# A change to a kernel

A Trainium2 kernel in Tile. Each change is traced through the code before it is run; then its result is given, and at the end why.

## The inputs

From the reference program:

~~~python
D_MODEL = 2048
BATCH = 1
SEQ = 256
DEPTH = 1
D_SSM = D_MODEL // 2
D_ATTN = D_MODEL // 2
D_MIX = D_SSM + D_ATTN
SSM_GROUP = 16
N_SSM_GROUPS = D_SSM // SSM_GROUP
SSM_STATE = 64
DT_MIN = 1e-3
DT_MAX = 1e-1
HEAD_DIM = 128
N_HEADS = D_ATTN // HEAD_DIM
N_KV = 2
HPG = N_HEADS // N_KV
CMP_LEN = 32
CMP_STRIDE = 16
CMP_HIDDEN = 256
SLC_LEN = 64
SLC_TOPK = 16
WINDOW = 512
Q_BLOCK = 128
N_BRANCH = 3
N_BUCKETS = 32
MAX_DISTANCE = 1024
PEER_HEADS = 8
PEER_NKEYS = 128
PEER_EXPERTS = PEER_NKEYS * PEER_NKEYS
PEER_DKEY = 256
PEER_TOPK = 16
PEER_CHUNK = 128
KV_COLS = N_BRANCH * 2 * N_KV * HEAD_DIM
GATE_COLS = N_BRANCH * N_HEADS
D_IN = D_SSM + D_ATTN + KV_COLS + GATE_COLS
N_ADA = 6
EPS = 1e-6
NEG = -1e30
FORCED = 1e6
_first_inputs = first_inputs
_narrow_inputs = first_inputs
CHUNK = 64
D_A = 768
K_A = 31
POOL_WINDOWS = (2, 4, 8, 16)
N_POOL_GROUPS = 4
POOL_GROUP = 128
D_B = N_POOL_GROUPS * POOL_GROUP
D_C = 768
K_C = 3
D_IN_2 = 2 * D_A + D_B + 3 * D_C
def setup_inputs(seed=0):
    out = dict(first_inputs(seed))
    for name, value in second_inputs(seed + 1).items():
        if name != "x":
            out[name + "_2"] = value
    return out
def setup_inputs(seed=0):
    import zlib
    import numpy as np
    out = dict(_drawn_inputs(seed))
    spreads = {}
    factors = {}
    for name, (base, spread) in spreads.items():
        noise = np.random.default_rng([zlib.crc32(name.encode()), seed]).standard_normal(out[name].shape)
        drawn = base * np.exp(spread * noise) if base else spread * noise
        out[name] = __import__('jax').numpy.asarray(drawn.astype(out[name].dtype))
    for name, factor in factors.items():
        out[name] = (out[name] * factor).astype(out[name].dtype)
    return out
~~~

## The kernel

This version passes the check below. Parts that the changes do not touch are left out, as marked.

~~~python
from collections import deque
from contextlib import ExitStack
import concourse.bass as bass
from concourse import mybir
F32 = mybir.dt.float32
F32R = mybir.dt.float32r
BF16 = mybir.dt.bfloat16
I32 = mybir.dt.int32
U32 = mybir.dt.uint32
AF = mybir.ActivationFunctionType
OP = mybir.AluOpType
AX = mybir.AxisListType
PSUM = bass.MemoryType.PSUM
DRAM = bass.MemoryType.DRAM
L = 256
D = 2048
KD = 16
EPS = 1e-6
NEG = -1e30
LOG2E = 1.4426950408889634
LN2_HI = 0.693359375
LN2_LO = -2.12194440e-4
MAGIC = 12582912.0
GE = 8
PE_ADA = [4, 5, 6, 7, 0, 1, 2, 3, 8, 9, 10, 11]
DVE_ADA = list(range(48, 96))
NRAW, NW, NADR, NGT = 4, 3, 2, 18
GATE_COST = 3.6
SLOW = ([1] * 9, [0] * 4, [0] * 6 + [1] * 2, [2] * 4, [1] * 16)
PEER_PUMP, MIX_PUMP = (2.6, 3.6, 3.6), (1.8, 1.8, 2.0, 1.8)
VEC = {}
_at = 0
for _name, _n in (
    ("b_ada", 96), ("norm1", 16), ("norm2", 16), ("beta", 16), ("b_glu", 8), ("final", 16),
    ("g_mix", 16), ("b_gate", 48), ("b_glu2", 12), ("w_dw_a", 186), ("b_dw_a", 6), ("ln_g", 6),
    ("ln_b", 6), ("pool_scale", 4), ("w_dw_c", 18), ("g_mlp", 16), ("g_final", 16),
    ("pe_k", 32), ("pe_v", 32), ("ssm_d", 32),
):
    VEC[_name] = (_at, _n)
    _at += _n
NVEC = _at
CON = {}
_at = 0
for _name, _n in (
    ("ident", 128), ("iota", 128), ("valid", 30), ("decay", 64), ("invcnt", 64), ("rows32", 32),
    ("spread", 128), ("shift", 512), ("flip", 128), ("onehot", 384), ("fan", 256),
):
    CON[_name] = (_at, _n)
    _at += _n
NCON, NCON2 = CON["spread"][0], CON["flip"][0]
def program(tc, I, out):
    nc = tc.nc
    V, S, G, T = nc.vector, nc.scalar, nc.gpsimd, nc.tensor
    with ExitStack() as top:
        body(top, tc, nc, V, S, G, T, I, out)
def body(top, tc, nc, V, S, G, T, I, out):
    def pool(name, space=None, stack=top):
        kw = {} if space is None else {"space": space}
        if space != DRAM:
            kw["reuse_waits"] = "tile"
        return stack.enter_context(tc.tile_pool(name=name, bufs=1, **kw))
    cp = pool("cp")
    wp = pool("wp")
    hp = pool("hp")
    start_stack = ExitStack()
    banks = [start_stack.enter_context(tc.tile_pool(name="ps0", bufs=1, space=PSUM, reuse_waits="tile"))]
    dr = pool("dr", DRAM)
    uid = [0]
    def tl(p, shape, dt=F32, tag=None, bufs=1):
        uid[0] += 1
        return p.tile(shape, dt, name=f"{tag}_{uid[0]}", tag=tag, bufs=bufs)
    def mm_bank():
        return tl(banks[0], [128, 512], F32, "mm", 3)
    def aux_bank():
        return tl(banks[0], [128, 512], F32, "aux", 3 if len(banks) > 1 else 2)
    def acc_bank():
        return tl(banks[0], [128, 512], F32, "acc", 2)
    par = tl(cp, [128, 3, 32], F32, "par")
    nc.sync.dma_start(par, I["ssm_par"])
    con = tl(cp, [128, NCON], F32, "con")
    nc.sync.dma_start(con, I["con"][:, :NCON])
    vec = tl(cp, [128, NVEC], F32, "vec")
    nc.sync.dma_start(vec, I["vec"])
    def C(name):
        a, n = CON[name]
        return con[:, a:a + n]
    def VC(name):
        a, n = VEC[name]
        return vec[:, a:a + n]
    ident = C("ident")
    ones = tl(cp, [128, 128], F32, "ones")
    V.memset(ones, 1.0)
    todo = deque()
    fill = deque()
    purse = [0.0]
    slow = deque()
    def pump(us=2.8, nslow=1):
        if fill:
            fill.popleft()()
        purse[0] = min(purse[0] + us, 6.0)
        while todo and purse[0] > 0:
            cost, fn = todo.popleft()
            with tc.issue_after(last_split[0]):
                fn()
            purse[0] -= cost
        for _ in range(nslow):
            if slow:
                slow.popleft()()
    def flush(queue):
        while queue:
            fn = queue.popleft()
            (fn[1] if queue is todo else fn)()
    last_load, last_split = [None], [None]
    def ins_of(i):
        return getattr(i, "ins", i)
    def load_behind(dst, src):
        if last_load[0] is None:
            nc.sync.dma_start(dst, src)
        else:
            with tc.issue_after(ins_of(last_load[0])):
                nc.sync.dma_start(dst, src)
    def load_half(src):
        r = tl(wp, [128, 1024], F32, "raw", NRAW)
        last_load[0] = nc.sync.dma_start(r, src)
        wh = tl(wp, [128, 1024], F32R, "wh", NW)
        wl = tl(wp, [128, 1024], F32R, "wl", NW)
        S.activation(wh, r, AF.Copy)
        last_split[0] = ins_of(V.tensor_tensor(wl, r, wh.bitcast(F32), op=OP.subtract))
        return wh, wl
    def load_w(src):
        return [load_half(src[:, i * 1024:(i + 1) * 1024]) for i in range(2)]
    adp = [None]
    def big_raw():
        return tl(adp[0][0], [128, 2048], F32, "adr", adp[0][1])
    def block(halves, b):
        wh, wl = halves[b // 8]
        o = (b % 8) * 128
        return wh[:, o:o + 128], wl[:, o:o + 128]
    def mm3(p, w, x, st, sp):
        T.matmul(p, w[0], x[0], start=st, stop=False)
        T.matmul(p, w[0], x[1], start=False, stop=False)
        T.matmul(p, w[1], x[0], start=False, stop=sp)
    class Pair:
        def __init__(self, p, n, tag, bufs):
            self.h = [tl(p, [128, 8, L], F32R, tag, bufs) for _ in range((n + 7) // 8)]
            self.l = [tl(p, [128, 8, L], F32R, tag, bufs) for _ in range((n + 7) // 8)]
        def __getitem__(self, k):
            return self.h[k // 8][:, k % 8], self.l[k // 8][:, k % 8]
    def split(dst, src, eng=None):
        S.activation(dst[0], src, AF.Copy)
        V.tensor_tensor(dst[1], src, dst[0].bitcast(F32), op=OP.subtract)
    def gemm_tile(halves, blocks, x, ks=None):
        p = mm_bank()[:, :L]
        ks = list(range(len(blocks))) if ks is None else ks
        for i, (b, k) in enumerate(zip(blocks, ks)):
            mm3(p, block(halves, b), x[k], i == 0, i == len(blocks) - 1)
        return p
    def row_sum(acc):
        p = aux_bank()[:, :L]
        T.matmul(p, ones, acc, start=True, stop=True)
        return p
    def token_sum(acc):
        p = aux_bank()[:, :2]
        for i in range(2):
            T.matmul(p[:, i:i + 1], acc[:, 128 * i:128 * i + 128], ones[:, 0:1], start=True, stop=True)
        return p
    def small():
        return tl(cp, [128, 2], F32, "nsm", 12)
    def rsqrt_tok(m):
        y, t = small(), small()
        S.activation(y, m, AF.Sqrt)
        V.reciprocal(y, y)
        V.tensor_tensor(t, y, y, op=OP.mult)
        V.tensor_tensor(t, t, m, op=OP.mult)
        V.tensor_scalar(t, t, -0.5, 1.5, op0=OP.mult, op1=OP.add)
        V.tensor_tensor(y, y, t, op=OP.mult)
        return y
    def rstd_tok(p, n):
        m = small()
        V.tensor_scalar(m, p, 1.0 / n, EPS, op0=OP.mult, op1=OP.add)
        return rsqrt_tok(m)
    def spread_tok(y, turned=False):
        dg = tl(cp, [128, 2, 128], F32, "diag", 1)
        V.tensor_tensor(dg, ident.unsqueeze(1).to_broadcast([128, 2, 128]), y.unsqueeze(2).to_broadcast([128, 2, 128]),
                        op=OP.mult)
        p = aux_bank()[:, :L]
        T.matmul(p.rearrange("p (c j) -> p j c", j=4) if turned else p, ones, dg.rearrange("p i t -> p (i t)"),
                 start=True, stop=True)
        r = tl(cp, [128, L], F32, "nrm", 3)
        S.activation(r, p, AF.Copy)
        return r
    def rstd_of(acc, n, turned=False):
        return spread_tok(rstd_tok(token_sum(acc), n), turned)
    class SumSq:
        def __init__(self, scp):
            self.acc = tl(scp, [128, L], F32, "ssq", 2)
            self.scp = scp
            self.n = 0
        def add(self, src, scale=1.0, eng=V):
            if self.n == 0:
                S.activation(self.acc, src, AF.Square, scale=scale)
            else:
                t = tl(self.scp, [128, L], F32, "sqt", 2)
                S.activation(t, src, AF.Square, scale=scale)
                eng.tensor_tensor(self.acc, self.acc, t, op=OP.add)
            self.n += 1
    def scaled_pair(dst, src, gain, rstd, shift, scp):
        t = tl(scp, [128, L], F32, "hft", 2)
        V.scalar_tensor_tensor(t, src, gain, rstd, op0=OP.mult, op1=OP.mult)
        S.activation(dst[0], t, AF.Identity, bias=shift)
        V.scalar_tensor_tensor(dst[1], t, shift, dst[0].bitcast(F32), op0=OP.add, op1=OP.subtract)
    def gained(dst, src, gain):
        S.activation(dst[0], src, AF.Copy, scale=gain)
        V.scalar_tensor_tensor(dst[1], src, gain, dst[0].bitcast(F32), op0=OP.mult, op1=OP.subtract)
    b1 = ExitStack()
# ... lines 216 to 219 left out
    def xtile():
        return tl(cp, [128, 8, L], F32, "b8", 3)
    craw = tl(cp, [128, 16], F32, "craw")
    nc.sync.dma_start(craw, I["c_fm"])
    csig = tl(cp, [128, 16], F32, "csig")
    S.activation(csig, craw, AF.Sigmoid)
# ... lines 226 to 230 left out
    def early_raw():
        n = turn[0] = turn[0] + 1
        if n % 4 == 3:
            return [xtile().rearrange("p a b -> p (a b)")]
        if n % 4 == 0:
            return [tl(kp, [128, 1024], F32, "t4", 2) for _ in range(2)]
        return [big_raw()]
    def ada_parts(b, early=False):
# ... lines 239 to 257 left out
        return [lambda c=c: part(c) for c in range(4)]
    def ada_block(b, early=True):
        for fn in ada_parts(b, early):
            fn()
    def cb_make():
        cb = xtile().rearrange("p a b -> p (a b)")
        nc.sync.dma_start(cb, I["c"].to_broadcast([128, D]))
        sg = big_raw()
        S.activation(sg, cb, AF.Sigmoid)
        V.tensor_tensor(cb, cb, sg, op=OP.mult)
        return cb
    def ada_tile(j):
        raw = big_raw()
        load_behind(raw, I["w_ada_dve"][DVE_ADA.index(j)])
        V.scalar_tensor_tensor(raw, raw, 1.0, cb, op0=OP.mult, op1=OP.mult, accum_out=ada[:, j:j + 1])
    xs = [xtile() for _ in range(2)]
# ... lines 274 to 303 left out
        for i, (wh, wl) in enumerate(halves):
# ... lines 305 to 322 left out
    def smx(n, dt=F32):
        return tl(sp_, [128, n], dt, f"sm{n}", {32: 24, 64: 8, 96: 16}[n])
    def sm():
        return smx(32)
    lr, li, ld = par[:, 0], par[:, 1], par[:, 2]
    def tt(o, a, b, op):
        V.tensor_tensor(o, a, b, op=op)
        return o
    def expo(x, n_=32):
        def sm(dt=F32):
            return smx(n_, dt)
        t = sm()
        V.tensor_scalar(t, x, -87.0, 88.0, op0=OP.max, op1=OP.min)
        n = sm()
        V.tensor_scalar(n, t, LOG2E, MAGIC, op0=OP.mult, op1=OP.add)
# ... lines 338 to 345 left out
        V.tensor_scalar(n, n, 127.0, 8388608.0, op0=OP.add, op1=OP.mult)
        ni = sm(I32)
        V.tensor_copy(ni, n)
        V.scalar_tensor_tensor(q, q, 1.0, ni.bitcast(F32), op0=OP.add, op1=OP.mult)
        return q
    def sincos(x, n_):
        def sm(dt=F32):
            return smx(n_, dt)
        n = sm()
        V.tensor_scalar(n, x, 0.6366197723675814, MAGIC, op0=OP.mult, op1=OP.add)
# ... lines 356 to 363 left out
        V.tensor_single_scalar(q1, q, 1, op=OP.bitwise_and)
        q2 = sm(I32)
        V.tensor_scalar(q2, q, 1, 1, op0=OP.arith_shift_right, op1=OP.bitwise_and)
        qx = sm(I32)
        V.tensor_tensor(qx, q1, q2, op=OP.bitwise_xor)
# ... lines 369 to 374 left out
        V.scalar_tensor_tensor(s, s, 1.0, r, op0=OP.add, op1=OP.mult)
# ... lines 376 to 380 left out
        V.tensor_scalar(c, c, 1.0, None, op0=OP.add)
# ... lines 382 to 395 left out
    def cmul(ore, oim, are, aim, bre, bim, t1, t2, minus=None, eng=V):
        eng.tensor_tensor(t1, are, bre, op=OP.mult)
        eng.tensor_tensor(t2, aim, bim, op=OP.mult)
        eng.tensor_tensor(ore, t1, t2, op=OP.subtract)
        eng.tensor_tensor(t1, are if minus is None else minus, bim, op=OP.mult)
        eng.tensor_tensor(t2, aim, bre, op=OP.mult)
        eng.tensor_tensor(oim, t1, t2, op=OP.add if minus is None else OP.subtract)
    def ssm_params():
# ... lines 404 to 421 left out
        t1, t2 = sm(), sm()
# ... lines 423 to 445 left out
        for lev in range(2):
            P_ = ph[:, lev]
# ... lines 448 to 487 left out
        pw = aux_bank().rearrange("p (r x) -> p r x", r=2)
        T.matmul(pw.rearrange("p r x -> p (r x)"), spread[0:8], w8.rearrange("p r x -> p (r x)"), start=True, stop=True)
        t1, t2 = (tl(pt_, [128, L], F32, "pt", 2) for _ in range(2))
        cmul(bop[:, 0], bop[:, 1], pw[:, 0], pw[:, 1], bw[:, 0], bw[:, 1], t1, t2)
        def a_(r):
            return apow[:, r, :, q0:q0 + 4].rearrange("p k i -> p i k").unsqueeze(3).to_broadcast([128, 4, 5, 16])
        def c_(r):
            return cst[:, r].unsqueeze(2).to_broadcast([128, 4, 5, 16])
# ... lines 496 to 498 left out
        def w_(r):
            return wt[:, 3, r, q0:q0 + 4].unsqueeze(2).to_broadcast([128, 4, 16])
# ... lines 501 to 508 left out
    FULL = list(range(16))
    z8 = xtile()
# ... lines 511 to 513 left out
    def t1k():
        return tl(sp_, [128, L], F32, "t1", 9)
    def by_row(d, q):
        return d[q].rearrange("j h i c -> (h i) j c")
    def ssm_store_u(t, p):
        u = t1k().rearrange("p (j c) -> p j c", j=4)
        S.activation(u, p.rearrange("p (c j) -> p j c", j=4), AF.Copy)
        for q in range(2):
            nc.scalar.dma_start(by_row(udr[t], q), u[64 * q:64 * q + 64])
        nc.gpsimd.dma_start(bias[:, t], udr[t].rearrange("q j h i c -> (q j h) (i c)"))
# ... lines 524 to 552 left out
        def ph_(lev, r):
            p = ph[:, lev, r, q0:q0 + 4]
            return (p.unsqueeze(2) if lev == 0 else p.unsqueeze(3)).to_broadcast([128, 4, 8, 8])
        def v8(x):
            return x.rearrange("p (i a b) -> p i a b", i=4, a=8)
# ... lines 558 to 573 left out
        st = sts[t % len(sts)]
        def c63(x):
            return x.rearrange("p (i c) -> p i c", i=4)[:, :, 0:63]
# ... lines 577 to 587 left out
        up, kop, cop, st = mid.pop(t)
        py = aux_bank()[:, :L].rearrange("p (i c) -> p i c", i=4)
# ... lines 590 to 650 left out
    def compress(s):
        got = {}
        def part(c):
# ... lines 654 to 687 left out
            else:
                q = aux_bank()[:, :256].rearrange("p (g d) -> p g d", g=2)
                for g in range(2):
                    for m in range(2):
                        T.matmul(q[:, g], hid[:, m, 128 * g:128 * g + 128], w2[:, 1, m], start=(m == 0), stop=(m == 1))
                S.activation(vc, q, AF.Copy)
        return [lambda c=c: part(c) for c in range(4)]
    fill.extend(compress(0) + compress(1))
    gate = tl(ap_, [128, 2, 32], F32, "gate")
    p = aux_bank()[:, :64].rearrange("p (i g) -> p i g", i=2)
    for i in range(2):
        T.transpose(p[:, i], gsig[:, i * 128:(i + 1) * 128], ident[:32, :32])
    V.tensor_copy(gate, p)
    def relative():
        rb = tl(ap_, [33, 8], F32, "rb")
        V.memset(rb, NEG)
        nc.sync.dma_start(rb[0:32], I["rel_bias"])
        p = aux_bank()[:8, :384]
        T.matmul(p, rb, con2[:33, 128:512], start=True, stop=True)
        rv = tl(ap_, [8, 384], F32, "rv")
        V.tensor_copy(rv, p)
        rdr = tl(dr, [8, 384], F32, "rdr")
        nc.sync.dma_start(rdr, rv)
        for hh in range(8):
            hk = tl(ap_, [128, L], F32, "t1", 8)
            nc.sync.dma_start(hk, bass.AP(tensor=rdr.tensor, offset=rdr.offset + hh * 384, ap=[[1, 128], [1, L]]))
            p = aux_bank()[:, :L]
            T.matmul(p, con2[:, 0:128], hk, start=True, stop=True)
            S.activation(bias[:, hh], p, AF.Copy)
    vsw = tl(ap_, [128, 2, 512], F32, "vsw")
    for f in range(4):
        vt = tl(ap_, [128, L], F32, "t1", 8)
        S.activation(vt, gemm_tile(load_w(win[17 + f]), FULL, h1), AF.Copy)
        p = aux_bank()[:, :L].rearrange("p (i d) -> p i d", i=2)
        for i in range(2):
            T.transpose(p[:, i], vt[:, 128 * i:128 * i + 128], ident)
# ... lines 724 to 730 left out
    def q_tile(f):
        qy[f] = tl(ap_, [128, L], F32, "qy", 11)
        S.activation(qy[f], gemm_tile(load_w(win[9 + f]), FULL, h1), AF.Copy, scale=128.0 ** -0.5)
        pump(0, SLOW[2][f])
    def compressed(g):
        p2 = aux_bank()[:, :256].rearrange("p (i t) -> p i t", i=2)
        for i in range(2):
            nk = 7 if i == 0 else 15
            p = aux_bank()[:, :64].rearrange("p (h n) -> p h n", h=4)
            for hd in range(4):
                T.matmul(p[:, hd, :15], qy[4 * g + hd][:, i * 128:(i + 1) * 128], kc[:, g, 0:15], start=True, stop=True)
            lc = tl(ap_, [128, 4, 16], F32, "lc", 2)
            lv = lc[:, :, :nk]
            V.tensor_tensor(lv, p[:, :, :nk], bias[:, 4 * g:4 * g + 4, 31 + 128 * (1 - i):256:16], op=OP.add)
            mx = tl(ap_, [128, 4], F32, "mx8", 4)
            V.tensor_reduce(mx, lv, axis=AX.X, op=OP.max)
            V.tensor_tensor(lv, lv, mx.unsqueeze(2).to_broadcast([128, 4, nk]), op=OP.subtract)
            S.activation(lv, lv, AF.Exp)
            sm4 = tl(ap_, [128, 4], F32, "mx8", 4)
# ... lines 750 to 753 left out
            G.memset(pc, 0.0)
            V.tensor_tensor(lv, lv, C("valid")[:, 15 * i:15 * i + nk].unsqueeze(1).to_broadcast([128, 4, nk]), op=OP.mult)
            V.tensor_tensor(pc[:, :, :nk], lv, sm4.unsqueeze(2).to_broadcast([128, 4, nk]), op=OP.mult)
            T.transpose(p2[:, i], pc.rearrange("p h n -> p (h n)"), ident)
        S.activation(ptc[:, g].rearrange("p (i t) -> p i t", i=2), p2, AF.Copy)
# ... lines 759 to 761 left out
    def attend_a(hd):
        soft[hd] = []
        for i in range(2):
            n = 128 * (i + 1)
            p = aux_bank()[:, :2 * n].rearrange("p (b s) -> p b s", b=2)
            T.matmul(p, qy[hd][:, i * 128:(i + 1) * 128], ksw[:, hd // 4, :, :n], start=True, stop=True)
            lg = tl(ap_, [128, 2, n], F32, f"lg{i}", 3)
            bsl = bias[:, hd, 128 * (1 - i):256]
            V.tensor_tensor(lg, p, bsl.unsqueeze(1).to_broadcast([128, 2, n]), op=OP.add)
            mx = tl(ap_, [128, 2], F32, "mx2", 8)
            V.tensor_reduce(mx, lg, axis=AX.X, op=OP.max, negate=True)
            sm2 = tl(ap_, [128, 2], F32, "mx2", 8)
            for b in range(2):
# ... lines 775 to 777 left out
            for b in range(2):
                S.activation(lg[:, b], lg[:, b], AF.Copy, scale=sm2[:, b:b + 1])
            soft[hd].append(lg)
    def attend_b(hd):
        g = hd // 4
        pts = []
        for i, lg in enumerate(soft.pop(hd)):
            pt = aux_bank()[:, :256 * (i + 1)].rearrange("p (b s t) -> p b s t", b=2, t=128)
            for b in range(2):
                for s in range(i + 1):
                    T.transpose(pt[:, b, s], lg[:, b, s * 128:(s + 1) * 128], ident)
            pts_ = tl(ap_, [128, 2, i + 1, 128], F32, f"pts{i}", 2)
            S.activation(pts_, pt, AF.Copy)
            pts.append(pts_)
        po = acc_bank()[:, :L]
        r = 32 * (hd % 4)
        T.matmul(po, vc[r:r + 32, g], ptc[r:r + 32, g], start=True, stop=False)
        for i in range(2):
            for b in range(2):
                for s in range(i + 1):
                    T.matmul(po[:, i * 128:(i + 1) * 128], vsw[:, s, b * 256 + g * 128:b * 256 + g * 128 + 128],
                             pts[i][:, b, s], start=False, stop=(i == 1 and b == 1 and s == 1))
        ss_a.add(po)
        mixed[8 + hd] = tl(ap_, [128, L], F32R, "qy", 11), ql[hd // 4][:, hd % 4]
        gained(mixed[8 + hd], po, VC("beta")[:, 8 + hd:9 + hd])
    q_tile(0)
    q_tile(1)
# ... lines 805 to 814 left out
    compressed(1)
    zp = Pair(hp, 8, "hp", 4)
    for t in range(8):
        split(zp[t], z8[:, t])
    ss_s = SumSq(norm)
    zm = Pair(hp, 8, "hp", 4)
    for c in range(4):
        hv = load_w(I["w_glu"][c])
        for f in range(2):
# ... lines 824 to 827 left out
            o = tl(ap_, [128, L], F32, "t1", 8)
            V.tensor_tensor(o, z8[:, t], sg, op=OP.mult)
            ss_s.add(o)
            mixed[t] = zm[t]
            gained([v.rearrange("p (c j) -> p j c", j=4) for v in zm[t]], o.rearrange("p (j c) -> p j c", j=4),
                   VC("beta")[:, t:t + 1])
        if c == 0:
# ... lines 835 to 843 left out
    V.tensor_tensor(g1, ada[:, 32:48], VC("b_ada")[:, 32:48], op=OP.add)
    xs = [xtile() for _ in range(2)]
    for i in range(2):
        nc.sync.dma_start(xs[i], I["x"][:, i * 8:(i + 1) * 8, :])
    ss2 = SumSq(norm)
    def out_tile(d):
        hv = load_w(I["w_out"][d])
        p = mm_bank().rearrange("p (s t) -> p s t", s=2)
        for s in (1, 0):
            for k in range(8 * s, 8 * s + 8):
                mm3(p[:, s], block(hv, k), mixed[k], k == 8 * s, k == 8 * s + 7)
        return p
    ahead = deque([out_tile(0)])
    rs = [None, rstd_of(ss_a.acc, 1024)]
    for d in range(16):
        if d < 15:
            ahead.append(out_tile(d + 1))
        if d == 0:
            rs[0] = rstd_of(ss_s.acc, 1024, True)
        p = ahead.popleft()
        xt = xs[d // 8][:, d % 8]
        t1, t2 = tl(ap_, [128, L], F32, "t1", 8), tl(ap_, [128, L], F32, "t1", 8)
        V.tensor_tensor(t1, p[:, 1], rs[1], op=OP.mult)
        V.tensor_tensor(t2, p[:, 0], rs[0], op=OP.mult)
        G.tensor_tensor(t1, t1, t2, op=OP.add)
        V.scalar_tensor_tensor(xt, t1, g1[:, d:d + 1], xt, op0=OP.mult, op1=OP.add)
        ss2.add(xt, eng=G if d < 15 else V)
        pump(0, SLOW[4][d])
    flush(slow)
    gain2 = tl(cp, [128, 16], F32, "gain2")
    V.tensor_tensor(gain2, ada[:, 64:80], VC("b_ada")[:, 64:80], op=OP.add)
    V.scalar_tensor_tensor(gain2, gain2, 1.0, VC("norm2"), op0=OP.add, op1=OP.mult)
    sh2 = tl(cp, [128, 16], F32, "sh2")
    V.tensor_tensor(sh2, ada[:, 48:64], VC("b_ada")[:, 48:64], op=OP.add)
    rstd2 = rstd_of(ss2.acc, D)
    b1.close()
    pp = ExitStack()
    pe = pool("pe", stack=pp)
    xdr = tl(dr, [128, 16, L], F32, "xdr")
    for i in range(2):
        nc.sync.dma_start(xdr[:, 8 * i:8 * i + 8], xs[i])
    h2 = Pair(hp, 16, "hp", 4)
    for k in range(KD):
        scaled_pair(h2[k], xs[k // 8][:, k % 8], gain2[:, k:k + 1], rstd2, sh2[:, k:k + 1], norm)
    acts = {}
    eslot = tl(pe, [128, 3, L], F32, "eslot")
    se_stack = ExitStack()
    se_ = pool("sel", stack=se_stack)
    keys = tl(se_, [128, 2, 128], F32, "keys")
    nc.sync.dma_start(keys, I["peer_keys"])
    iota = C("iota")
    iota16 = tl(se_, [128, 16], BF16, "iota16")
    V.tensor_copy(iota16, iota[:, 0:16])
    v12 = [tl(se_, [128, 8, 2, 16], F32, "v12", 2) for _ in range(2)]
    i12 = [tl(se_, [128, 8, 2, 16], U32, "i12", 2) for _ in range(2)]
    sv = [tl(se_, [128, 8, 16], F32, "sv", 2) for _ in range(2)]
    si = [tl(se_, [128, 8, 16], U32, "si", 2) for _ in range(2)]
    def top16(vals, idx, src, n):
        V.max(vals[:, 0:8], src)
        V.max_index(idx[:, 0:8], vals[:, 0:8], src)
        rest = tl(se_, [128, 128], F32, "rest", 2)[:, :n]
        V.match_replace(rest, vals[:, 0:8], src, -3.0e38)
        V.max(vals[:, 8:16], rest)
        V.max_index(idx[:, 8:16], vals[:, 8:16], rest)
    def select(hd, q1, q2):
        for i in range(2):
            p = aux_bank()[:, :256]
            T.matmul(p[:, 0:128], q1[:, i * 128:(i + 1) * 128], keys[:, 0], start=True, stop=True)
            T.matmul(p[:, 128:256], q2[:, i * 128:(i + 1) * 128], keys[:, 1], start=True, stop=True)
            sc = tl(se_, [128, 2, 128], F32, "sc", 2)
            S.activation(sc.rearrange("p a b -> p (a b)"), p, AF.Copy)
            for a in range(2):
                yield
                top16(v12[i][:, hd, a], i12[i][:, hd, a], sc[:, a], 128)
            yield
            cand = tl(se_, [128, 88], F32, "cand", 2)
            for r0, nr, w, at in ((0, 1, 16, 0), (1, 3, 8, 16), (4, 12, 4, 40)):
                V.tensor_tensor(cand[:, at:at + nr * w].rearrange("p (r c) -> p r c", r=nr),
                                v12[i][:, hd, 0, r0:r0 + nr].unsqueeze(2).to_broadcast([128, nr, w]),
                                v12[i][:, hd, 1, 0:w].unsqueeze(1).to_broadcast([128, nr, w]), op=OP.add)
            top16(sv[i][:, hd], si[i][:, hd], cand, 88)
            yield
    esel = [tl(se_, [128, 3, 128], F32, "esel", 2) for _ in range(2)]
    def slots(i, h0, nh):
        n = 16 * nh
        heads = slice(h0, h0 + nh)
        es = esel[i][:, :, 16 * h0:16 * h0 + n]
        pos = si[i][:, heads].rearrange("p h s -> p (h s)")
        sh = tl(se_, [128, 3, n], U32, "sh", 1)
        V.tensor_single_scalar(sh[:, 0], pos, 3, op=OP.logical_shift_right)
        V.tensor_single_scalar(sh[:, 1], pos, 2, op=OP.logical_shift_right)
# ... lines 935 to 939 left out
        V.scalar_tensor_tensor(r, f[:, 0], -1.0, r, op0=OP.add, op1=OP.max)
        V.tensor_scalar(u, r, 4.0, 24.0, op0=OP.mult, op1=OP.add)
        V.tensor_scalar(w, r, 8.0, 8.0, op0=OP.mult, op1=OP.add)
        V.tensor_tensor(u, u, w, op=OP.min)
        V.scalar_tensor_tensor(u, r, 16.0, u, op0=OP.mult, op1=OP.min)
        yield
        rc = tl(se_, [128, 2, n], BF16, "rc", 1)
        V.tensor_copy(rc[:, 0], r)
        V.tensor_tensor(rc[:, 1], f[:, 2], u, op=OP.subtract)
        num = tl(se_, [128, nh, 2, 16], BF16, "num", 1)
        V.tensor_copy(num, i12[i][:, heads])
        for a in range(2):
            yield
            hot = tl(se_, [128, n, 16], BF16, "hot", 1)
            V.tensor_tensor(hot, rc[:, a].unsqueeze(2).to_broadcast([128, n, 16]),
                            iota16.unsqueeze(1).to_broadcast([128, n, 16]), op=OP.is_equal)
            h4 = hot.rearrange("p (h s) r -> p h s r", h=nh)
            V.tensor_tensor(h4, h4, num[:, :, a].unsqueeze(2).to_broadcast([128, nh, 16, 16]), op=OP.mult)
            yield
            for m in (8, 4, 2):
                V.tensor_tensor(hot[:, :, 0:m], hot[:, :, 0:m], hot[:, :, m:2 * m], op=OP.add)
            V.tensor_tensor(es[:, a], hot[:, :, 0], hot[:, :, 1], op=OP.add)
        yield
        e = sv[i][:, heads]
        top = tl(se_, [128, nh], F32, "first", 1)
        V.tensor_copy(top, e[:, :, 0])
        V.tensor_tensor(e, e, top.unsqueeze(2).to_broadcast([128, nh, 16]), op=OP.subtract)
        S.activation(e, e, AF.Exp)
        se = tl(se_, [128, nh], F32, "se", 1)
        V.tensor_reduce(se, e, axis=AX.X, op=OP.add)
        V.reciprocal(se, se)
        V.tensor_tensor(es[:, 2].rearrange("p (h s) -> p h s", h=nh), e, se.unsqueeze(2).to_broadcast([128, nh, 16]), op=OP.mult)
        yield
        if h0 + nh < 8:
            return
        p = aux_bank()[:, :384].rearrange("p (a t) -> p a t", a=3)
        for a in range(3):
            T.transpose(p[:, a], esel[i][:, a], ident)
        S.activation(eslot[:, :, i * 128:(i + 1) * 128], p, AF.Copy)
    def in_pieces(run, n, cost):
        for _ in range(n):
            todo.append((cost, lambda: next(run, None)))
    NG = 128 // GE
    gdr = tl(dr, [16, 128, 128, 16], F32, "gdr")
    gst = {}
    AHEAD = 6
    def up_tile(g, e):
        if e == 0:
            acts[g] = tl(pe, [128, GE, L], F32, "act", AHEAD)
        p = gemm_tile(load_w(I["peer_u"][g * GE + e]), FULL, h2)
        S.activation(acts[g][:, e], p, AF.Gelu_apprx_tanh)
    def gate_tokens(b):
        if b % 2 == 0:
            gst[0] = tl(ga, [128, 128, 16], F32, "gst", 2)
        st = gst[0]
        io = iota.unsqueeze(1).to_broadcast([128, 4, 128])
        for q in range(2):
            t = 8 * b + 4 * q
            def fan(col):
                return col[:, t:t + 4].unsqueeze(2).to_broadcast([128, 4, 128])
            oh2 = tl(ga, [128, 4, 128], F32R, "oh2", 2)
            oh1 = tl(ga, [128, 4, 128], F32, "oh1", 2)
            row = tl(ga, [128, 4, 2, 128], F32R, "row", 2)
            V.tensor_tensor(oh1, io, fan(eslot[:, 0]), op=OP.is_equal)
            V.tensor_tensor(oh2, io, fan(eslot[:, 1]), op=OP.is_equal)
            for j in range(4):
                S.activation(row[:, j, 0], oh1[:, j], AF.Copy, scale=gh[:, t + j:t + j + 1].bitcast(F32))
            G.tensor_tensor(row[:, :, 1], oh1, fan(gl), op=OP.mult)
            for i in range(2):
                p = aux_bank().rearrange("p (t a e) -> p t a e", t=2, a=2)
                for j in range(2):
                    T.matmul(p[:, j].rearrange("p a e -> p (a e)"), oh2[:, 2 * i + j],
                             row[:, 2 * i + j].rearrange("p a e -> p (a e)"), start=True, stop=True)
                at = (t + 2 * i) % 16
                o = st[:, :, at:at + 2].rearrange("p e t -> p t e")
                S.activation(o, p[:, :, 0], AF.Copy)
                V.tensor_tensor(o, p[:, :, 1], o, op=OP.add)
        if b % 2:
            nc.sync.dma_start(gdr[b // 2], st)
    def weigh(g):
        gt = tl(pw, [128, 16, GE, 16], F32, "p8", 4)
        nc.sync.dma_start(gt, gdr[:, :, g * GE:(g + 1) * GE, :].rearrange("b p e t -> p b e t"))
        a = acts.pop(g)
        w = Pair(pw, GE, "p8", 4)
        for q in range(4):
            sl = slice(q * GE // 4, (q + 1) * GE // 4)
            V.tensor_tensor(a[:, sl].rearrange("p e (b t) -> p e b t", t=16), a[:, sl].rearrange("p e (b t) -> p e b t", t=16),
                            gt[:, :, sl].rearrange("p b e t -> p e b t"), op=OP.mult)
            S.activation(w.h[0][:, sl], a[:, sl], AF.Copy)
            V.tensor_tensor(w.l[0][:, sl], a[:, sl], w.h[0][:, sl].bitcast(F32), op=OP.subtract)
        return w
    def down(src, w, d_done):
        for dp in range(8):
            hv = load_w(src[dp])
            for f in range(2):
                p = gemm_tile(hv, list(range(8 * f, 8 * f + 8)), w)
                d_done(2 * dp + f, p)
    ups = deque((g, e) for g in range(NG) for e in range(GE))
    for hd in range(8):
        qs = []
        for a in range(2):
            q = tl(se_, [128, L], F32, "pq", 4)
            S.activation(q, gemm_tile(load_w(I["peer_w_q"][2 * hd + a]), FULL, h2), AF.Copy)
            qs.append(q)
            pump(PEER_PUMP[0])
        in_pieces(select(hd, *qs), 8, 0.9)
        if hd >= 2:
            up_tile(*ups.popleft())
            pump(PEER_PUMP[0])
        if hd % 4 == 3:
            for i in range(2):
                in_pieces(slots(i, hd - 3, 4), 8, 0.9)
    while todo:
        up_tile(*ups.popleft())
        pump(PEER_PUMP[1])
    se_stack.close()
    ga_stack = ExitStack()
    ga = pool("gates", stack=ga_stack)
    gh, gl = tl(ga, [128, L], F32R, "gh"), tl(ga, [128, L], F32, "gl")
    S.activation(gh, eslot[:, 2], AF.Copy)
    V.tensor_tensor(gl, eslot[:, 2], gh.bitcast(F32), op=OP.subtract)
    for b in range(32):
        todo.append((GATE_COST, lambda b=b: gate_tokens(b)))
    while todo:
        up_tile(*ups.popleft())
        pump(PEER_PUMP[2])
    ga_stack.close()
    pw = pool("pw", stack=pp)
    while len(ups) > (NG - AHEAD) * GE:
        up_tile(*ups.popleft())
    ss3, ss4 = SumSq(norm), SumSq(norm)
    gmix = tl(cp, [128, 16], F32, "gmix")
    V.tensor_tensor(gmix, VC("final"), VC("g_mix"), op=OP.mult)
    last = {}
    def moe_done(d, p):
        xt = xs[d // 8][:, d % 8]
        if g == 0:
            S.activation(xt, p, AF.Copy)
            return
        if g < NG - 1:
            V.tensor_tensor(xt, p, xt, op=OP.add)
            if g == NG - 2:
                V.scalar_tensor_tensor(xt, xt, g2[:, d:d + 1], last["x"][d // 8][:, d % 8], op0=OP.mult, op1=OP.add)
            return
        V.scalar_tensor_tensor(xt, p, g2[:, d:d + 1], xt, op0=OP.mult, op1=OP.add)
        eng = G if d < 14 else V
        ss3.add(xt, eng=eng)
        ss4.add(xt, scale=VC("final")[:, d:d + 1], eng=eng)
        gained(last["h"][d], xt, gmix[:, d:d + 1])
    adp[0] = pw, 1
    g2 = tl(cp, [128, 16], F32, "g2")
    for g in range(NG):
        w = weigh(g)
        if 1 <= g <= 8:
            for j in range(2):
                ada_tile(78 + 2 * g + j)
        if g == NG - 2:
            V.tensor_tensor(g2, ada[:, 80:96], VC("b_ada")[:, 80:96], op=OP.add)
            last["x"] = [tl(pe, [128, 8, L], F32, "act", AHEAD) for _ in range(2)]
            for i in range(2):
                nc.sync.dma_start(last["x"][i], xdr[:, 8 * i:8 * i + 8])
        if g == NG - 1:
            h = last["h"] = Pair(hp, 16, "hp", 4)
        down(I["peer_v"][g], w, moe_done)
        for e in range(GE):
            if ups:
                up_tile(*ups.popleft())
    p3 = token_sum(ss3.acc)
    m4 = small()
    V.tensor_scalar(m4, p3, EPS / D, EPS * EPS, op0=OP.mult, op1=OP.add)
    V.scalar_tensor_tensor(m4, token_sum(ss4.acc), 1.0 / D, m4, op0=OP.mult, op1=OP.add)
    rab = spread_tok(rsqrt_tok(m4))
    ra = spread_tok(rstd_tok(p3, D))
    pp.close()
    p2_ = ExitStack()
    b2 = pool("b2", stack=p2_)
    abc = Pair(b2, 16, "B8", 4)
    early_stack = ExitStack()
    b2e = pool("b2e", stack=early_stack)
    def u1():
        return tl(b2e, [128, L], F32, "u1", 8)
    def later(cost, fn, *a, **kw):
        todo.append((cost, lambda: fn(*a, **kw)))
    r2 = tl(b2e, [128, L], F32, "r2")
    V.tensor_tensor(r2, rab, rab, op=OP.mult)
    def rescale(k):
        xt = xs[k // 8][:, k % 8]
        V.scalar_tensor_tensor(xt, xt, VC("final")[:, k:k + 1], ra, op0=OP.mult, op1=OP.mult)
    w_in2 = I["w_in2"]
    ua = tl(b2e, [128, 6, 30 + L], F32, "ua")
    V.memset(ua[:, :, 0:30], 0.0)
    va = tl(b2e, [128, 6, L], F32, "va")
    mu = tl(b2e, [128, L], F32, "mu")
    wa = VC("w_dw_a").rearrange("p (i k) -> p i k", i=6)
    def conv_a(i):
        def first():
            V.tensor_scalar(va[:, i], ua[:, i, 0:L], wa[:, i, 0:1], VC("b_dw_a")[:, i:i + 1], op0=OP.mult, op1=OP.add)
        def tap(k):
            V.scalar_tensor_tensor(va[:, i], ua[:, i, k:k + L], wa[:, i, k:k + 1], va[:, i], op0=OP.mult, op1=OP.add)
        def total():
            if i == 0:
                V.tensor_copy(mu, va[:, 0])
            else:
                V.tensor_tensor(mu, mu, va[:, i], op=OP.add)
        later(0.4, first)
        for k in range(1, 31):
            later(0.35, tap, k)
        later(0.35, total)
    for i in range(6):
        pa = gemm_tile(load_w(w_in2[2 * i]), FULL, h)
        ta = u1()
        V.tensor_tensor(ta, pa, rab, op=OP.mult)
        pump(MIX_PUMP[0])
        pg = gemm_tile(load_w(w_in2[2 * i + 1]), FULL, h)
        sg = u1()
        V.tensor_tensor(sg, pg, rab, op=OP.mult)
        S.activation(sg, sg, AF.Sigmoid, bias=VC("b_glu2")[:, 6 + i:7 + i])
        V.scalar_tensor_tensor(ua[:, i, 30:], ta, VC("b_glu2")[:, i:i + 1], sg, op0=OP.add, op1=OP.mult)
        pump(MIX_PUMP[0])
        conv_a(i)
    for k in range(KD):
# ... lines 1161 to 1163 left out
    for i in range(6):
        gc = u1()
        S.activation(gc, gemm_tile(load_w(w_in2[12 + 2 * i]), FULL, h), AF.Copy)
        pump(MIX_PUMP[1])
        px = gemm_tile(load_w(w_in2[13 + 2 * i]), FULL, h)
        cin = tl(b2e, [128, 2 + L], F32, "cin", 2)
        V.memset(cin[:, 0:2], 0.0)
        V.tensor_tensor(gc, px, gc, op=OP.mult)
# ... lines 1172 to 1176 left out
        V.tensor_tensor(co, co, rab, op=OP.mult)
        convs.append(co)
        pump(MIX_PUMP[1] - 0.8)
    for i in range(6):
        t = u1()
        V.tensor_tensor(t, gemm_tile(load_w(w_in2[24 + i]), FULL, h), convs[i], op=OP.mult)
        split(abc[10 + i], t)
        pump(MIX_PUMP[0])
    wg = tl(b2e, [128, 4, 128], F32, "wg")
    nc.sync.dma_start(wg, I["w_pool"])
    def pooled(g, zb):
        w = 2 << g
# ... lines 1189 to 1198 left out
        V.tensor_tensor(po[:, 0:16], po[:, 0:16], zb[:, 0:16], op=OP.subtract)
        p = aux_bank()[:, :L]
        T.matmul(p, wg[:, g], po, start=True, stop=True)
        t = u1()
        S.activation(t, p, AF.Copy, scale=VC("pool_scale")[:, g:g + 1])
        split(abc[6 + g], t)
    for g in range(4):
        zb = u1()
        V.tensor_tensor(zb, gemm_tile(load_w(w_in2[30 + g]), FULL, h), rab, op=OP.mult)
        pump(MIX_PUMP[3])
        todo.appendleft((2.5, lambda g=g, zb=zb: pooled(g, zb)))
    ln = {}
    def ln_mean():
        ln["mean"] = tl(b2e, [128, L], F32, "mu2")
        S.activation(ln["mean"], row_sum(mu), AF.Copy, scale=1.0 / 768)
        ln["ss"] = SumSq(norm)
    def ln_center(i):
        V.tensor_tensor(va[:, i], va[:, i], ln["mean"], op=OP.subtract)
        ln["ss"].add(va[:, i])
    def ln_rstd():
        ln["r"] = rstd_of(ln["ss"].acc, 768)
    def ln_silu(i):
        t = u1()
        V.scalar_tensor_tensor(t, va[:, i], VC("ln_g")[:, i:i + 1], ln["r"], op0=OP.mult, op1=OP.mult)
        sg = u1()
        S.activation(sg, t, AF.Sigmoid, bias=VC("ln_b")[:, i:i + 1])
        V.scalar_tensor_tensor(t, t, VC("ln_b")[:, i:i + 1], sg, op0=OP.add, op1=OP.mult)
        split(abc[i], t)
# ... lines 1227 to 1234 left out
    def gate_row(d):
        gates[d] = []
        for b in range(3):
            gt = tl(b2, [128, L], F32, "gt", NGT)
            V.tensor_tensor(gt, gemm_tile(load_w(I["w_gate"][3 * d + b]), FULL, h), rab, op=OP.mult)
            S.activation(gt, gt, AF.Sigmoid, bias=VC("b_gate")[:, 16 * b + d:16 * b + d + 1])
            gates[d].append(gt)
            if todo:
                pump(MIX_PUMP[2])
    def merge(d):
        if not branch:
            early_stack.close()
            branch["merged"] = Pair(pool("b2l", stack=p2_), 16, "mg", 4)
        hv = load_w(I["w_abc"][d])
        gts = gates.pop(d)
        for b, (lo, hi) in enumerate(((0, 6), (6, 10), (10, 16))):
            bl = list(range(lo, hi))
            p = gemm_tile(hv, bl, abc, ks=bl)
            V.tensor_tensor(gts[b], p, gts[b], op=OP.mult)
        V.tensor_tensor(gts[0], gts[0], gts[1], op=OP.add)
        V.tensor_tensor(gts[0], gts[0], gts[2], op=OP.add)
        split(branch["merged"][d], gts[0])
    at = 0
    for d in range(16):
        gate_row(d)
        if len(gates) * 3 + 3 > NGT:
            flush(todo)
        for _ in range(2):
            if not todo and at <= d:
                merge(at)
                at += 1
    while at < 16:
        merge(at)
        at += 1
    merged = branch["merged"]
    ss5 = SumSq(norm)
    hm = Pair(hp, 16, "hp", 4)
    for d in range(16):
        p = gemm_tile(load_w(I["w_o"][d]), FULL, merged)
        xt = xs[d // 8][:, d % 8]
        V.tensor_tensor(xt, p, xt, op=OP.add)
        ss5.add(xt)
        gained(hm[d], xt, VC("g_mlp")[:, d:d + 1])
    r5 = rstd_of(ss5.acc, D)
    p2_.close()
# ... lines 1280 to 1283 left out
    def mlp_up(g):
        hid[g] = Pair(ml, 8, "hid", 6)
        for e in range(8):
            p = gemm_tile(load_w(I["w_up"][8 * g + e]), FULL, hm)
            t = tl(ml, [128, L], F32, "m1", 4)
            V.tensor_tensor(t, p, r5, op=OP.mult)
            V.scalar_tensor_tensor(t, t, 0.0, t, op0=OP.max, op1=OP.mult)
            split(hid[g][e], t)
    mlp_up(0)
    for g in range(8):
        if g + 1 < 8:
            mlp_up(g + 1)
        def mlp_done(d, p, last=(g == 7)):
            xt = xs[d // 8][:, d % 8]
            V.tensor_tensor(xt, p, xt, op=OP.add)
            if last:
                ss6.add(xt)
                S.activation(xt, xt, AF.Copy, scale=VC("g_final")[:, d:d + 1])
        down(I["w_down"][g], hid.pop(g), mlp_done)
    r6 = rstd_of(ss6.acc, D)
    for d in range(16):
        xt = xs[d // 8][:, d % 8]
# ... lines 1306 to 1309 left out
def _fm(w, blocks=None):
    import numpy as np
    k, f = w.shape
    return np.ascontiguousarray(w.reshape(k // 128, 128, f // 128, 128).transpose(2, 1, 0, 3)).reshape(f // 128, 128, k)
def _cols(v):
    return v.reshape(-1, 128).T
def _spread(w, axis):
    import numpy as np
    w = np.moveaxis(w, axis, 0)
    v = w.reshape((-1, 4, 2, 16) + w.shape[1:])
    v = np.moveaxis(v, 1, 3).reshape(w.shape)
    return np.moveaxis(v, 0, axis)
def layout(a):
# ... lines 1323 to 1345 left out
    r["w_out"] = _fm(np.concatenate([_spread(w[:1024], 0), w[1024:]]))
    def st(v):
        return v.reshape(32, 2, 64).transpose(1, 2, 0).reshape(128, 32)
    ldt = np.broadcast_to(a["ssm_log_dt"][0][:, None], (64, 64))
# ... lines 1350 to 1421 left out
def kernel(**inputs):
# ... lines 1423 to 1428 left out
    I = {k[3:]: nc.dram_tensor(k, v.shape, mybir.dt.from_np(v.dtype), kind="ExternalInput").ap() for k, v in arrays.items()}
    out = nc.dram_tensor("out_0", (16, 128, L), F32, kind="ExternalOutput").ap()
# ... lines 1431 to 1436 left out
~~~

## The check

Each version is built for the chip and then run in the instruction-level simulator with its race detector on. The run must end, and the outputs must be finite and agree with the reference within bounds. A version can fail by a data race, a semaphore race, a deadlock, NaN or inf, wrong values, a read of memory that it has not written, or a refusal by the build. The simulator fills memory that was never written with NaN and refuses most reads of bytes that still belong to an earlier tile. Tile gives a tile its slot at its first write; tiles of one tag take their slots in the order in which the code first writes them, while other ready work may be reordered; a deadlock over slots is found when the kernel is built. The race detector takes semaphore waits and drains, with what follows from them, as order. Queue order serves between TensorE's matmuls and transposes, except in the row-tile case below; on another engine it does not order a compute instruction's write after an earlier compute instruction's read, whatever the distance. It also counts as data races, when nothing orders them, two engines on one PSUM bank and 32-partition quadrant, reads included; two matmuls from different row tiles of one tiling mode into one bank and quadrant; and two Pool instructions in which different Q7 cores both read or both write the same 16 partitions, the cores being counted from each operand's start partition. A wait on an engine's compute instruction covers its earlier compute instructions. Most reads of SBUF or PSUM bytes last written under another tensor's name are refused, padding included.

## Change 1, to the kernel above

~~~diff
--- before.py
+++ after.py
@@ -22,12 +22,13 @@
 LN2_LO = -2.12194440e-4
 MAGIC = 12582912.0
 GE = 8
+AHEAD = 7
 PE_ADA = [4, 5, 6, 7, 0, 1, 2, 3, 8, 9, 10, 11]
 DVE_ADA = list(range(48, 96))
 NRAW, NW, NADR, NGT = 4, 3, 2, 18
-GATE_COST = 3.6
+GATE_COST, LEAD = 1.8, 2
 SLOW = ([1] * 9, [0] * 4, [0] * 6 + [1] * 2, [2] * 4, [1] * 16)
-PEER_PUMP, MIX_PUMP = (2.6, 3.6, 3.6), (1.8, 1.8, 2.0, 1.8)
+PEER_PUMP, MIX_PUMP = (2.6, 3.4, 3.1), (1.8, 1.8, 2.0, 1.8)
 VEC = {}
 _at = 0
 for _name, _n in (
@@ -886,6 +887,8 @@
     for k in range(KD):
         scaled_pair(h2[k], xs[k // 8][:, k % 8], gain2[:, k:k + 1], rstd2, sh2[:, k:k + 1], norm)
     acts = {}
+    free = [tl(pe, [128, GE, L], F32, f"act{i}") for i in range(AHEAD - 2)]
+    free[2:2] = xs
     eslot = tl(pe, [128, 3, L], F32, "eslot")
     se_stack = ExitStack()
     se_ = pool("sel", stack=se_stack)
@@ -982,51 +985,60 @@
     NG = 128 // GE
     gdr = tl(dr, [16, 128, 128, 16], F32, "gdr")
     gst = {}
-    AHEAD = 6
     def up_tile(g, e):
         if e == 0:
-            acts[g] = tl(pe, [128, GE, L], F32, "act", AHEAD)
+            acts[g] = free.pop(0)
         p = gemm_tile(load_w(I["peer_u"][g * GE + e]), FULL, h2)
         S.activation(acts[g][:, e], p, AF.Gelu_apprx_tanh)
-    def gate_tokens(b):
-        if b % 2 == 0:
+    rows = deque()
+    def gate_rows(q):
+        t = 4 * q
+        io = iota.unsqueeze(1).to_broadcast([128, 4, 128])
+        def fan(col):
+            return col[:, t:t + 4].unsqueeze(2).to_broadcast([128, 4, 128])
+        oh2 = tl(ga, [128, 4, 128], F32R, "oh2", LEAD + 1)
+        oh1 = tl(ga, [128, 4, 128], F32, "oh1", 2)
+        row = tl(ga, [128, 4, 2, 128], F32R, "row", LEAD + 1)
+        V.tensor_tensor(oh1, io, fan(eslot[:, 0]), op=OP.is_equal)
+        V.tensor_tensor(oh2, io, fan(eslot[:, 1]), op=OP.is_equal)
+        for j in range(4):
+            S.activation(row[:, j, 0], oh1[:, j], AF.Copy, scale=gh[:, t + j:t + j + 1].bitcast(F32))
+        G.tensor_tensor(row[:, :, 1], oh1, fan(gl), op=OP.mult)
+        rows.append((oh2, row))
+    def gate_tokens(q):
+        if q % 4 == 0:
             gst[0] = tl(ga, [128, 128, 16], F32, "gst", 2)
-        st = gst[0]
-        io = iota.unsqueeze(1).to_broadcast([128, 4, 128])
-        for q in range(2):
-            t = 8 * b + 4 * q
-            def fan(col):
-                return col[:, t:t + 4].unsqueeze(2).to_broadcast([128, 4, 128])
-            oh2 = tl(ga, [128, 4, 128], F32R, "oh2", 2)
-            oh1 = tl(ga, [128, 4, 128], F32, "oh1", 2)
-            row = tl(ga, [128, 4, 2, 128], F32R, "row", 2)
-            V.tensor_tensor(oh1, io, fan(eslot[:, 0]), op=OP.is_equal)
-            V.tensor_tensor(oh2, io, fan(eslot[:, 1]), op=OP.is_equal)
-            for j in range(4):
-                S.activation(row[:, j, 0], oh1[:, j], AF.Copy, scale=gh[:, t + j:t + j + 1].bitcast(F32))
-            G.tensor_tensor(row[:, :, 1], oh1, fan(gl), op=OP.mult)
-            for i in range(2):
-                p = aux_bank().rearrange("p (t a e) -> p t a e", t=2, a=2)
-                for j in range(2):
-                    T.matmul(p[:, j].rearrange("p a e -> p (a e)"), oh2[:, 2 * i + j],
-                             row[:, 2 * i + j].rearrange("p a e -> p (a e)"), start=True, stop=True)
-                at = (t + 2 * i) % 16
-                o = st[:, :, at:at + 2].rearrange("p e t -> p t e")
-                S.activation(o, p[:, :, 0], AF.Copy)
-                V.tensor_tensor(o, p[:, :, 1], o, op=OP.add)
-        if b % 2:
-            nc.sync.dma_start(gdr[b // 2], st)
-    def weigh(g):
-        gt = tl(pw, [128, 16, GE, 16], F32, "p8", 4)
+        oh2, row = rows.popleft()
+        for i in range(2):
+            p = (acc_bank if i else aux_bank)().rearrange("p (t a e) -> p t a e", t=2, a=2)
+            for j in range(2):
+                T.matmul(p[:, j].rearrange("p a e -> p (a e)"), oh2[:, 2 * i + j],
+                         row[:, 2 * i + j].rearrange("p a e -> p (a e)"), start=True, stop=True)
+            at = 4 * (q % 4) + 2 * i
+            o = gst[0][:, :, at:at + 2].rearrange("p e t -> p t e")
+            S.activation(o, p[:, :, 0], AF.Copy)
+            V.tensor_tensor(o, p[:, :, 1], o, op=OP.add)
+        if q % 4 == 3:
+            nc.sync.dma_start(gdr[q // 4], gst[0])
+    def gate_step(q):
+        if q >= LEAD:
+            gate_tokens(q - LEAD)
+        if q < 64:
+            gate_rows(q)
+    def gates_of(g):
+        gt = tl(pw, [128, 16, GE, 16], F32, "p8", 5)
         nc.sync.dma_start(gt, gdr[:, :, g * GE:(g + 1) * GE, :].rearrange("b p e t -> p b e t"))
+        return gt
+    def weigh(g, gt):
         a = acts.pop(g)
-        w = Pair(pw, GE, "p8", 4)
+        w = Pair(pw, GE, "p8", 5)
         for q in range(4):
             sl = slice(q * GE // 4, (q + 1) * GE // 4)
             V.tensor_tensor(a[:, sl].rearrange("p e (b t) -> p e b t", t=16), a[:, sl].rearrange("p e (b t) -> p e b t", t=16),
                             gt[:, :, sl].rearrange("p b e t -> p e b t"), op=OP.mult)
             S.activation(w.h[0][:, sl], a[:, sl], AF.Copy)
             V.tensor_tensor(w.l[0][:, sl], a[:, sl], w.h[0][:, sl].bitcast(F32), op=OP.subtract)
+        free.append(a)
         return w
     def down(src, w, d_done):
         for dp in range(8):
@@ -1058,51 +1070,58 @@
     gh, gl = tl(ga, [128, L], F32R, "gh"), tl(ga, [128, L], F32, "gl")
     S.activation(gh, eslot[:, 2], AF.Copy)
     V.tensor_tensor(gl, eslot[:, 2], gh.bitcast(F32), op=OP.subtract)
-    for b in range(32):
-        todo.append((GATE_COST, lambda b=b: gate_tokens(b)))
+    for q in range(64 + LEAD):
+        todo.append((GATE_COST, lambda q=q: gate_step(q)))
+    n0 = len(ups)
     while todo:
         up_tile(*ups.popleft())
         pump(PEER_PUMP[2])
+    print("ups", 128 - n0, n0 - len(ups))
     ga_stack.close()
     pw = pool("pw", stack=pp)
-    while len(ups) > (NG - AHEAD) * GE:
-        up_tile(*ups.popleft())
     ss3, ss4 = SumSq(norm), SumSq(norm)
     gmix = tl(cp, [128, 16], F32, "gmix")
     V.tensor_tensor(gmix, VC("final"), VC("g_mix"), op=OP.mult)
-    last = {}
     def moe_done(d, p):
-        xt = xs[d // 8][:, d % 8]
+        xt, sm = xs[d // 8][:, d % 8], total[d // 8][:, d % 8]
         if g == 0:
-            S.activation(xt, p, AF.Copy)
+            S.activation(sm, p, AF.Copy)
             return
         if g < NG - 1:
-            V.tensor_tensor(xt, p, xt, op=OP.add)
+            V.tensor_tensor(sm, p, sm, op=OP.add)
             if g == NG - 2:
-                V.scalar_tensor_tensor(xt, xt, g2[:, d:d + 1], last["x"][d // 8][:, d % 8], op0=OP.mult, op1=OP.add)
+                V.scalar_tensor_tensor(xt, sm, g2[:, d:d + 1], xt, op0=OP.mult, op1=OP.add)
             return
         V.scalar_tensor_tensor(xt, p, g2[:, d:d + 1], xt, op0=OP.mult, op1=OP.add)
         eng = G if d < 14 else V
         ss3.add(xt, eng=eng)
         ss4.add(xt, scale=VC("final")[:, d:d + 1], eng=eng)
-        gained(last["h"][d], xt, gmix[:, d:d + 1])
+        gained(last[d], xt, gmix[:, d:d + 1])
     adp[0] = pw, 1
     g2 = tl(cp, [128, 16], F32, "g2")
+    gt = gates_of(0)
+    for _ in range(2):
+        up_tile(*ups.popleft())
+    w = weigh(0, gt)
+    wn = weigh(1, gates_of(1))
+    while len(ups) > (NG - AHEAD) * GE:
+        up_tile(*ups.popleft())
+    total = [free.pop(0) for _ in range(2)]
     for g in range(NG):
-        w = weigh(g)
+        if g:
+            w = wn if g == 1 else weigh(g, gates_of(g))
         if 1 <= g <= 8:
             for j in range(2):
                 ada_tile(78 + 2 * g + j)
         if g == NG - 2:
             V.tensor_tensor(g2, ada[:, 80:96], VC("b_ada")[:, 80:96], op=OP.add)
-            last["x"] = [tl(pe, [128, 8, L], F32, "act", AHEAD) for _ in range(2)]
             for i in range(2):
-                nc.sync.dma_start(last["x"][i], xdr[:, 8 * i:8 * i + 8])
+                nc.sync.dma_start(xs[i], xdr[:, 8 * i:8 * i + 8])
         if g == NG - 1:
-            h = last["h"] = Pair(hp, 16, "hp", 4)
+            h = last = Pair(hp, 16, "hp", 4)
         down(I["peer_v"][g], w, moe_done)
         for e in range(GE):
-            if ups:
+            if g > 1 and ups:
                 up_tile(*ups.popleft())
     p3 = token_sum(ss3.acc)
     m4 = small()
~~~

### Trace

1. The diff in order.
- Constants: `AHEAD = 7` becomes a module name, `GATE_COST, LEAD = 1.8, 2`, and the `PEER_PUMP` values change.
- After h2: `free` holds five `act{i}` tiles of pool `pe`, with `xs` inserted at index 2.
- `up_tile`: a group takes `free.pop(0)` instead of a new tile of tag `act`.
- Gates: split into `gate_rows(q)` and `gate_tokens(q)`, each for 4 tokens. `oh2` and `row` get 3 slots, and the second PSUM tile comes from `acc_bank`.
- `gates_of` and `weigh(g, gt)`: tag `p8` goes from 4 to 5 slots, and `weigh` appends `a` to `free`.
- Driver: 66 gate steps, plus a print.
- `moe_done`: the sum goes to `total`, and `xs` is reloaded from `xdr` at g = 14.
- Main loop: weights for groups 0 and 1 are prepared first, and no up tile is issued for g = 0 and 1.

2. Names. The local `AHEAD` in `body` is removed, so `range(AHEAD - 2)` reads the module name. `total` in `conv_a` and `sm` in `moe_done` are locals of their own functions. `last` is bound by `h = last = Pair(...)` before `down` at g = 15, the only trip that reads it. `g`, `ga`, `pw` and `total` are closure cells bound before the calls.

3. Does `free.pop(0)` ever meet an empty list? The list is act0, act1, xs0, xs1, act2, act3, act4, enough for 7 groups, or 56 tiles. The number issued by the pumps must be counted.
- The purse reaches its cap of 6 at hd 1, unless it started well below zero. Todo is taken as empty there.
- hd 1: 6.0 runs 7 pieces of 0.9 to -0.3, then 2.3 runs the last to 1.4. Eight more pieces are added.
- hd 2: 4.0 runs 5 (-0.5), 2.1 runs 3 (-0.6). Add 8; after one up tile, 2.0 runs 3 (-0.7), leaving 5.
- hd 3: 1.9 runs 3, 1.8 runs 2 (0.0). Add 8; 2.6 runs 3 (-0.1), leaving 5. Sixteen slot pieces make 21.
- hd 4 leaves 20 (-0.4), hd 5 leaves 19 (-0.7), hd 6 leaves 19 (-0.1), hd 7 leaves 18 (-0.4), and 16 slot pieces make 34.

Six up tiles have been issued.

4. First while loop: 3.4k - 0.4 must exceed 33 * 0.9 = 29.7, so k = 9, and the purse ends at 30.2 - 30.6 = -0.4. Gates: 3.1k - 0.4 must exceed 65 * 1.8 = 117, so k = 38. The total is 6 + 9 + 38 = 53. A float residue at a purse of zero moves one piece between pumps but keeps the balance of purse and queue. The limit here is 54, since two more tiles follow before the first `weigh`. A small deficit at the start could add one tile, which still fits.

5. The free list from there. Tiles 54 and 55 are in group 6, whose buffer act4 is already taken. `weigh(0, gt)` appends act0 and `weigh(1, ...)` appends act1. `len(ups)` is 73, above (16 - 7) * 8 = 72, so one tile completes group 6. `total` pops act0 and act1, and the list is empty. g = 0 and 1 issue no up tile. g = 2 frees xs0 and group 7 takes it; g = 3 frees xs1 for group 8; act2, act3, act4 go to groups 9, 10, 11. g = 7 frees xs0 for group 12, g = 8 xs1 for 13, g = 9 act2 for 14, g = 10 act3 for 15. Each `weigh(g)` finds eight complete tiles.

6. Is `xs` overwritten while its old value is needed? `nc.sync.dma_start(xdr[:, 8 * i:8 * i + 8], xs[i])` stores it, and `scaled_pair(h2[k], xs[...]...)` reads it, both in the code before group 2 writes at up tile 16. Tile tracks both as write after read on the same tile. At g = 14 the DMA into `xs[i]` follows the reads by `weigh(12)` and `weigh(13)`; groups 14 and 15 sit in act2 and act3. `xdr` keeps its name and is fully written. The bytes of `xs` keep one tile name throughout, so every read sees its own tensor.

7. Same-engine reuse: the Gelu write by ScalarE into xs0 comes after `S.activation(w.h[0][:, sl], a[:, sl], AF.Copy)` read it. Queue order would not serve on ScalarE. The VectorE subtract reads `w.h`, so it waits for that copy, and it also reads `a`; the Gelu write must wait for the subtract. Order follows. The first ScalarE write of `total` into act0 and act1 has the same chain.

8. Values in `moe_done`. g = 0 writes `sm`, g = 1 to 14 add p, and at 14 `xt = sm * g2 + xt` with `xt` the reloaded residual. g = 15 adds p * g2. This is the former sum. `ada_tile` covers columns 80 to 95 by g = 8, before `g2` is formed.

9. Tag `p8`, first writes in code order: gt0, w0.h, w0.l, gt1, w1.h, w1.l. Five slots hold the first five. w1.l needs the slot of gt0, whose last read is the multiply in `weigh(0)`, earlier in the code and waiting on nothing later. gt2 then takes gt1's slot, and w2 takes slots of w0, last read in `down(0)`, issued before. No cycle.

10. Gate indices. Step q = 0 and 1 make rows only; step 2 does `gate_tokens(0)`, then rows 2; step 30 does tokens 28 and rows 30; steps 64 and 65 do tokens 62 and 63. `row` and `oh2` have three slots: when rows 3 are written, entry 0 was read by `gate_tokens(0)` one step before. `at = 4 * (q % 4) + 2 * i` covers 0 to 14, equal to the old (t + 2i) % 16. `gdr[q // 4]` is stored at q = 3, 7, ..., 63, all 16 blocks, before `gates_of(0)` reads them through the tracked DRAM tile.

11. PSUM. `acc_bank` has 2 banks, `mm` 3 and `aux` at most 3: 8 in all, the chip's count. `attend_b` uses the same tag. Where `banks` is changed is left out. Can ScalarE and VectorE collide in one bank? `S.activation(o, p[:, :, 0])` writes `o`, and `V.tensor_tensor(o, p[:, :, 1], o)` reads it, so the second waits. Both matmuls have start and stop set and use disjoint columns. The PSUM page of the Trainium skill says `first_mm` clears bits and not data, so the first half stays intact.

12. Space, per partition. Expert loop: `pe` falls by 8 KiB (six act slots to five) and `pw` rises by 8 KiB, for no net change. Gates: `oh2` adds 2 KiB and `row` adds 4 KiB, less the 8 KiB of `pe`, a net fall of 2 KiB. The select phase falls by 8 KiB.

13. Legality and neighbours. GpSimd reads and writes only SBUF in `gate_rows`. The act operands keep shape [128, 8, 256] and F32. `h2` is last read by up tile 128 in g = 10, before the `hp` tiles of g = 15. The `issue_after` edge points from gate work to an earlier split, and that split waits only on work before it in the code, so it closes no cycle.

14. Forecast: no fault was found. The riskiest new access is the Gelu write into `xs`, closed by the tracked reads of the xdr store, `scaled_pair` and the subtract in `weigh`. The remaining risk is the count of 53 up tiles against a limit of 54, which depends on a purse and queue partly set in left-out lines.

Verdict before the run: it passes the check (chance of passing: 88 in 100).

### Result

The version passed the check.

## Why change 1 passed

A near version deadlocked:

~~~text
DeadlockException: Deadlock detected!
Tile b8_951_5036 (needed by I-5038, InstDMACopy from kernel.py::848) is waiting for a slot of tag 'b8' of pool 'cp' (bufs=3); all of that tag's slots are held by b8_313_1536, b8_342_1670, b8_950_5035.
Tile t1_1138_6230 (needed by I-6232, InstTensorTensor from kernel.py::868) is waiting for a slot of tag 't1' of pool 'att' (bufs=8); all of that tag's slots are held by t1_1068_5782, t1_1079_5855, t1_1090_5928, t1_1101_6001, t1_1112_6074, t1_1123_6147, t1_1134_6220, t1_1137_6229.
[cut]
~~~

From that version to this one:

~~~diff
--- before.py
+++ after.py
@@ -23,5 +23,5 @@
 MAGIC = 12582912.0
 GE = 8
-AHEAD = 8
+AHEAD = 7
 PE_ADA = [4, 5, 6, 7, 0, 1, 2, 3, 8, 9, 10, 11]
 DVE_ADA = list(range(48, 96))
@@ -29,5 +29,5 @@
 GATE_COST, LEAD = 1.8, 2
 SLOW = ([1] * 9, [0] * 4, [0] * 6 + [1] * 2, [2] * 4, [1] * 16)
-PEER_PUMP, MIX_PUMP = (2.6, 3.4, 2.8), (1.8, 1.8, 2.0, 1.8)
+PEER_PUMP, MIX_PUMP = (2.6, 3.4, 3.1), (1.8, 1.8, 2.0, 1.8)
 VEC = {}
 _at = 0
@@ -888,6 +888,6 @@
         scaled_pair(h2[k], xs[k // 8][:, k % 8], gain2[:, k:k + 1], rstd2, sh2[:, k:k + 1], norm)
     acts = {}
-    free = [tl(pe, [128, GE, L], F32, f"act{i}") for i in range(AHEAD - 3)]
-    free[2:2] = [z8, *xs]
+    free = [tl(pe, [128, GE, L], F32, f"act{i}") for i in range(AHEAD - 2)]
+    free[2:2] = xs
     eslot = tl(pe, [128, 3, L], F32, "eslot")
     se_stack = ExitStack()
@@ -1011,5 +1011,5 @@
         oh2, row = rows.popleft()
         for i in range(2):
-            p = aux_bank().rearrange("p (t a e) -> p t a e", t=2, a=2)
+            p = (acc_bank if i else aux_bank)().rearrange("p (t a e) -> p t a e", t=2, a=2)
             for j in range(2):
                 T.matmul(p[:, j].rearrange("p a e -> p (a e)"), oh2[:, 2 * i + j],
~~~

The easiest place to break is `free[2:2] = xs`, which keeps two tiles of tag `b8` in use as group buffers. That tag has three slots in pool `cp`. `ada_tile` reads `cb` until g = 8, so `cb` needs one slot for that long. `xs` holds the other two anyway, because `scaled_pair`, the store to `xdr` and `moe_done` use the same tiles. The new uses therefore add no live tile, and `z8` can give up its slot after its last reads in the `w_glu` loop.

The near version wrote `free[2:2] = [z8, *xs]`. `up_tile` then writes `z8` in the expert phase, so its release moves behind that phase. `cb`, `z8` and two `xs` tiles make four for three slots. The message fits this: `b8_951_5036` waits while `b8_313_1536`, `b8_342_1670` and `b8_950_5035` hold all three. The first two are likely `cb` and `z8`, and the waiting tile the second of `xs`. The full `t1` tag is likely the stall behind it, since the `out_tile` loop needs `xs`.

The deciding rule comes from the message and the code: a slot stays held until the tile's last use in the code, however late that is.

On a chip. No chip run of this version is shown, and a pass in the simulator leaves that open.

The trace in hindsight. The forecast was right. One detail in step 6 is off by one: counted from 1, as in steps 5 and 13, group 2 begins at up tile 17, and 16 is its index from 0. The order argued there is unaffected. Recounting gives 15 up tiles before the gates, 38 during them, 53 in all, against a limit of 54, and the later buffer rotation also holds. Step 6 came closest to the deciding point with "The bytes of `xs` keep one tile name throughout", but no step counted the `b8` slots or named `cb` as the third long-lived tile. The pass settles for this build the doubt in step 14 about the count, which rested on a purse and queue partly set in left-out lines, and the change of `banks` that step 11 found left out.

To carry over. When a change reuses an existing tile as a buffer in a later phase, count the tiles of its tag that are live between its old last use and its new one. The reuse costs no slot if the tile was already held over that span.
